# A change to a kernel

A Trainium2 kernel in Tile for eight cores. Each change is traced through the code before it is run; then its result is given, and at the end why.

## The inputs

From the reference program:

~~~python
D_MODEL = 2048
BATCH = 1
SEQ = 512
DEPTH = 1
MIX_WIDTH = D_MODEL
ATTN_WIDTH = MIX_WIDTH // 2
CONV_WIDTH = MIX_WIDTH - ATTN_WIDTH
N_HEADS = 8
HEAD_DIM = ATTN_WIDTH // N_HEADS
QK_DIM = HEAD_DIM // 2
CONV_K = 3
D_FF = ((8 * D_MODEL + 3 * 256 - 1) // (3 * 256)) * 256
N_BUCKETS = 32
MAX_DISTANCE = 128
Q_BLOCK = 128
NORM_EPS = 1e-6
SUBLN_EPS = 1e-5
IN_COLS = 3 * ATTN_WIDTH + 3 * CONV_WIDTH
kernel_name = "hybrid_diffattn_shortconv_sandwich"
_drawn_inputs = setup_float32
def setup_float32(seed: int = 0) -> dict:
    key = jax.random.key(0)
    ks = jax.random.split(key, 20)
    f32 = jnp.float32
    nrm = lambda k, shape, s: jax.random.normal(k, shape, f32) * s
    gain = lambda k, shape: 1.0 + 0.05 * jax.random.normal(k, shape, f32)
    return {
        "x": jax.random.normal(ks[0], (BATCH, SEQ, D_MODEL), f32),
        "w_in": nrm(ks[1], (DEPTH, D_MODEL, IN_COLS), D_MODEL ** -0.5),
        "w_out": nrm(ks[2], (DEPTH, MIX_WIDTH, D_MODEL), MIX_WIDTH ** -0.5),
        "lambda_q1": nrm(ks[3], (DEPTH, QK_DIM), 0.1),
        "lambda_k1": nrm(ks[4], (DEPTH, QK_DIM), 0.1),
        "lambda_q2": nrm(ks[5], (DEPTH, QK_DIM), 0.1),
        "lambda_k2": nrm(ks[6], (DEPTH, QK_DIM), 0.1),
        "subln_gain": gain(ks[7], (DEPTH, HEAD_DIM)),
        "conv_w": nrm(ks[8], (DEPTH, CONV_K, CONV_WIDTH), CONV_K ** -0.5),
        "conv_norm_gain": gain(ks[9], (DEPTH, CONV_WIDTH)),
        "rel_bias": nrm(ks[10], (N_BUCKETS, N_HEADS), 0.5),
        "w_gate": nrm(ks[11], (DEPTH, D_MODEL, D_FF), D_MODEL ** -0.5),
        "w_up": nrm(ks[12], (DEPTH, D_MODEL, D_FF), D_MODEL ** -0.5),
        "w_down": nrm(ks[13], (DEPTH, D_FF, D_MODEL), D_FF ** -0.5),
        "norm_mix_pre": gain(ks[14], (DEPTH, D_MODEL)),
        "norm_mix_post": gain(ks[15], (DEPTH, D_MODEL)),
        "norm_ffn_pre": gain(ks[16], (DEPTH, D_MODEL)),
        "norm_ffn_post": gain(ks[17], (DEPTH, D_MODEL)),
    }
def setup_float32(seed=0):
    import zlib
    import numpy as np
    out = dict(_drawn_inputs(seed))
    spreads = {}
    factors = {'lambda_q1': 3.938, 'lambda_k1': 2.858, 'lambda_q2': 8.0}
    for name, (base, spread) in spreads.items():
        noise = np.random.default_rng([zlib.crc32(name.encode()), seed]).standard_normal(out[name].shape)
        drawn = base * np.exp(spread * noise) if base else spread * noise
        out[name] = __import__('jax').numpy.asarray(drawn.astype(out[name].dtype))
    for name, factor in factors.items():
        out[name] = (out[name] * factor).astype(out[name].dtype)
    return out
def setup_inputs():
    return {k: jnp.asarray(v).astype(jnp.bfloat16) for k, v in setup_float32(0).items()}
~~~

## The kernel

This version passes the check below.

~~~python
import math
import numpy as np
import ml_dtypes
import concourse.bass as bass
from concourse import mybir
BF = mybir.dt.bfloat16
F32 = mybir.dt.float32
ALU = mybir.AluOpType
ACT = mybir.ActivationFunctionType
AX = mybir.AxisListType
NOSYNC = mybir.DependencyInfo(mybir.DependencyClass.NoSync, mybir.DependencyReason.DATA)
SYNC = mybir.DependencyInfo(mybir.DependencyClass.Sync, mybir.DependencyReason.DATA)
GROUPS = [list(range(8))]
ALL = ("core_a", "core_b", "hbm")
D = 2048
S = 512
P = 128
KT = D // P
FF = 704
NEG = -1e30
def input_shard_spec():
    return {
        "w_gate": (None, None, ALL),
        "w_up": (None, None, ALL),
        "w_down": (None, ALL, None),
        "conv_w": (None, None, ALL),
        "conv_norm_gain": (None, ALL),
    }
def _bucket(n):
    n = max(n, 0)
    if n < 16:
        return n
    v = np.float32(np.log(np.float32(n) / np.float32(16.0))) / np.float32(math.log(8.0)) * np.float32(16.0)
    return min(16 + int(v), 31)
def kernel(tc, ins, outs):
    nc = tc.nc
    out = outs[0]
    ident_np = np.eye(P, dtype=np.float32)
    anti_np = ident_np[::-1].copy()
    sel_np = np.zeros((P, 2, 32), np.float32)
    for r in range(8):
        for a in range(16):
            for h in range(2):
                sel_np[r * 16 + a, h, h * 16 + a] = 1.0
    cb_np = np.concatenate([anti_np, sel_np.reshape(P, 64), np.ones((P, P), np.float32)], axis=1)
    bsel_np = np.zeros((P, P), np.float32)
    for i in range(P):
        for j in range(P):
            if i % 16 == j % 16:
                bsel_np[i, j] = 1.0
    oh_np = np.zeros((33, 384), np.float32)
    for m in range(384):
        dist = 255 - m
        if dist >= 0:
            oh_np[_bucket(dist), m] = 1.0
        else:
            oh_np[32, m] = 1.0
    id_d = nc.inline_tensor(ident_np.astype(ml_dtypes.bfloat16), name="idf")
    cb_d = nc.inline_tensor(cb_np.astype(ml_dtypes.bfloat16), name="cbf")
    bsel_d = nc.inline_tensor(bsel_np, name="bsel")
    oh_d = nc.inline_tensor(oh_np.astype(ml_dtypes.bfloat16), name="onehot")
    bias_d = nc.dram_tensor("bias_scratch", [1, 384], BF)
    x, w_in, w_out = ins["x"], ins["w_in"], ins["w_out"]
    import contextlib
    with contextlib.ExitStack() as st:
        cp = st.enter_context(tc.sbuf_pool(name="cp", bufs=1))
        wk = st.enter_context(tc.sbuf_pool(name="wk", bufs=2))
        ps = st.enter_context(tc.psum_pool(name="ps", bufs=4))
        def bank(name, dtype=F32):
            return ps.tile([P, 512 if dtype == F32 else 1024], dtype, name=name, tag="ps", bufs=4)
        def acc(name):
            return ps.tile([P, 512], F32, name=name, tag="acc", bufs=4)
        chain = []
        def wload(dst, src, depth=2):
            d = nc.sync.dma_start(out=dst, in_=src)
            if len(chain) >= depth:
                tc.add_manual_dep(d.ins, chain[-depth].ins.name, SYNC, reason="bound the loads in flight")
            chain.append(d)
        def gain(nm):
            g = cp.tile([P, 256], BF, name="g_" + nm)
            src = ins[nm][0, :].rearrange("(q o f) -> q o f", q=8, o=1)
            nc.sync.dma_start(out=g[:], in_=src.broadcast_to([8, 16, 256]))
            return g
        nc.scalar.preload_act_table_set("natural_log_exp_and_others")
        ident = cp.tile([P, P], BF, name="ident")
        nc.sync.dma_start(out=ident[:], in_=id_d[:])
        ident = ident[:]
        g16 = cp.tile([KT, P], BF, name="g16")
        nc.scalar.dma_start(out=g16[:], in_=ins["norm_mix_pre"][0, :].rearrange("(k p) -> k p", p=P))
        xn = cp.tile([P, 4, D], BF, name="xn", tag="rs")
        def load_x(t, c0=0, c1=D):
            if t < 2:
                nc.sync.dma_start(out=xn[:, t, c0:c1], in_=x[0, t * P:(t + 1) * P, c0:c1])
            else:
                wload(xn[:, t, c0:c1], x[0, t * P:(t + 1) * P, c0:c1])
        load_x(0, 0, 1024)
        load_x(0, 1024, D)
        load_x(1)
        spid = nc.sync.partition_id()
        gpid = nc.gpsimd.partition_id()
        cb = cp.tile([P, 320], BF, name="cb")
        nc.scalar.dma_start(out=cb[:], in_=cb_d[:])
        anti, sel, ones = cb[:, 0:128], cb[:, 128:192], cb[:, 192:320]
        wi = cp.tile([P, 6, KT, 128], BF, name="wi", tag="big")
        def load_wi(i, k0, k1):
            src = w_in[0, k0 * P:k1 * P, bass.ds(spid * 128 + 1024 * i, 128)]
            wload(wi[:, i, k0:k1, :], src.rearrange("(k p) f -> p k f", p=P))
        for k0 in (0, 8):
            for i in (0, 1, 2):
                load_wi(i, k0, k0 + 8)
        load_x(2)
        load_x(3)
        for k0 in (0, 8):
            for i in (4, 5, 3):
                load_wi(i, k0, k0 + 8)
        oh = cp.tile([33, 384], BF, name="oh")
        nc.scalar.dma_start(out=oh[:], in_=oh_d[:])
        rb = cp.tile([33, 1], BF, name="rb")
        nc.vector.memset(rb[:], NEG)
        nc.gpsimd.dma_start(out=rb[0:32, :], in_=ins["rel_bias"][:, bass.ds(gpid, 1)])
        lamt = cp.tile([P, 4, 64], BF, name="lamt")
        for i, nm in enumerate(("lambda_q1", "lambda_k1", "lambda_q2", "lambda_k2")):
            nc.gpsimd.dma_start(out=lamt[:, i, :], in_=ins[nm].broadcast_to([P, 64]))
        cw = cp.tile([P, 3], BF, name="cw")
        nc.gpsimd.dma_start(out=cw[:], in_=ins["conv_w"][0].rearrange("k c -> c k"))
        cg = cp.tile([P, 1], BF, name="cg")
        nc.gpsimd.dma_start(out=cg[:], in_=ins["conv_norm_gain"].rearrange("o c -> c o"))
        sg = cp.tile([P, 1], BF, name="sg")
        nc.gpsimd.dma_start(out=sg[:], in_=ins["subln_gain"].rearrange("o c -> c o"))
        xt = cp.tile([P, 4, 256], BF, name="xt")
        for t in range(4):
            src = x[0, bass.ds(spid * 16 + t * 128, 16), :]
            nc.sync.dma_start(out=xt[:, t, :], in_=src.rearrange("a (q f) -> q a f", q=8))
        bsel = cp.tile([P, P], F32, name="bsel")
        nc.sync.dma_start(out=bsel[:], in_=bsel_d[:])
        wo = cp.tile([P, 2, D], BF, name="wo")
        for i in range(2):
            wload(wo[:, i, :], w_out[0, bass.ds(spid * 128 + 1024 * i, 128), :])
        g_mix_post = gain("norm_mix_post")
        g_ffn_pre = gain("norm_ffn_pre")
        g_ffn_post = gain("norm_ffn_post")
        wg = cp.tile([P, KT, FF], BF, name="wg")
        wu = cp.tile([P, KT, FF], BF, name="wu")
        for c0, c1 in ((0, 256), (256, 512), (512, 704)):
            for k0 in range(0, KT, 8):
                for w_sb, nm in ((wg, "w_gate"), (wu, "w_up")):
                    src = ins[nm][0, k0 * P:(k0 + 8) * P, c0:c1]
                    wload(w_sb[:, k0:k0 + 8, c0:c1], src.rearrange("(k p) f -> p k f", p=P))
        warm = cp.tile([P, 512], BF, name="warm")
        nc.vector.memset(warm[:], 0.0)
        onesf = cp.tile([P, P], F32, name="onesf")
        nc.vector.memset(onesf[:], 1.0)
        nhalf = cp.tile([P, 1], F32, name="nhalf")
        nc.vector.memset(nhalf[:], -0.5)
        eps6 = cp.tile([P, 1], F32, name="eps6")
        nc.vector.memset(eps6[:], 1e-6)
        eps5 = cp.tile([P, 1], F32, name="eps5")
        nc.vector.memset(eps5[:], 1e-5)
        def rstd_act(ssq, n, eps, w=1, name="r"):
            ln = wk.tile([P, w], F32, name=name + "ln", bufs=2)
            nc.scalar.activation(ln[:], ssq, ACT.Ln, scale=1.0 / n, bias=eps[:, 0:1])
            r = wk.tile([P, w], F32, name=name + "rs", bufs=2)
            nc.scalar.activation(r[:], ln[:], ACT.Exp, scale=-0.5)
            return r
        def rstd_pow(ssq, n, eps, name="r"):
            ms = wk.tile([P, 1], F32, name=name + "ms", bufs=2)
            nc.vector.tensor_scalar(ms[:], ssq, 1.0 / n, eps, op0=ALU.mult, op1=ALU.add)
            r = wk.tile([P, 1], F32, name=name + "rs", bufs=2)
            nc.gpsimd.tensor_tensor(r[:], ms[:], nhalf[:], op=ALU.pow)
            return r
        def row_ssq(src, name):
            junk = wk.tile([P, 256], BF, name="junk", bufs=2)
            ss = wk.tile([P, 1], F32, name=name + "ss", bufs=2)
            nc.scalar.activation(junk[:], src, ACT.Square, accum_out=ss[:])
            pb = bank(name + "pb")
            nc.tensor.matmul(pb[:, 0:1], lhsT=bsel[:], rhs=ss[:], start=True, stop=True)
            return pb[:, 0:1]
        def send(cc, sem, dst, src, **pat):
            inc = cc.remote_dma_broadcast_einops(dst, src, remote_sem=sem, **pat)
            cc.wait_inc(sem, inc, acquire=[dst])
            return cc.last_trigger
        def sum_rows(rs, name):
            po = bank(name + "po")
            for h in range(2):
                for s in range(4):
                    q = 2 * s + h
                    nc.tensor.matmul(po[32 * s:32 * s + 32, 0:256], lhsT=sel[:, h * 32:(h + 1) * 32],
                                     rhs=rs[:, q * 256:(q + 1) * 256], start=(h == 0), stop=(h == 1),
                                     tile_position=(0, 32 * s), skip_group_check=True)
            return po
        hx = cp.tile([P, KT, S], BF, name="hx", tag="hx")
        h2 = cp.tile([P, 4, 8, 256], BF, name="h2")
        cr = cp.tile([8, S], F32, name="cr")
        bias_ps = bank("biasps")
        c0t = cp.tile([1, 1], F32, name="c0t")
        crow = cp.tile([1, 384], BF, name="crow")
        hank = cp.tile([P, 256], BF, name="hank")
        nlam = cp.tile([P, 1], F32, name="nlam")
        sg8 = cp.tile([P, 1], F32, name="sg8")
        cwf = cp.tile([P, 3], F32, name="cwf")
        cgf = cp.tile([P, 1], F32, name="cgf")
        def bias_table():
            nc.tensor.matmul(bias_ps[0:1, 0:384], lhsT=rb[:], rhs=oh[:], start=True, stop=True)
            nc.vector.tensor_copy(c0t[:], bias_ps[0:1, 0:1])
            nc.vector.tensor_scalar(crow[:], bias_ps[0:1, 0:384], c0t[:, 0:1], None, op0=ALU.subtract)
            src = crow[0:1, 0:384]
            src = bass.AP(src.tensor, src.offset, [src.ap[0], [1, P], [1, 256]])
            nc.gpsimd.dma_start(out=hank[:], in_=src)
        def small_values(after):
            lp = cp.tile([P, 2, 64], F32, name="lp")
            first = nc.vector.tensor_tensor(lp[:, 0, :], lamt[:, 0, :], lamt[:, 1, :], op=ALU.mult)
            nc.vector.tensor_tensor(lp[:, 1, :], lamt[:, 2, :], lamt[:, 3, :], op=ALU.mult)
            later(first, after)
            ls = cp.tile([P, 2], F32, name="ls")
            nc.vector.tensor_reduce(ls[:], lp[:], axis=AX.X, op=ALU.add)
            le = cp.tile([P, 2], F32, name="le")
            nc.scalar.activation(le[:], ls[:], ACT.Exp)
            nc.vector.scalar_tensor_tensor(nlam[:], le[:, 1:2], -0.2, le[:, 0:1], op0=ALU.add, op1=ALU.subtract)
            for i_ in (nc.vector.tensor_scalar(sg8[:], sg[:], 0.8, None, op0=ALU.mult),
                       nc.vector.tensor_copy(cwf[:], cw[:]), nc.vector.tensor_copy(cgf[:], cg[:])):
                later(i_, first)
        gT = cp.tile([P, KT], F32, name="gT")
        ss0 = cp.tile([P, 4], F32, name="ss0")
        ss4 = cp.tile([P, 2, 4], F32, name="ss4")
        R = cp.tile([P, S], F32, name="R")
        R2 = cp.tile([P, S], F32, name="R2")
        def xpose(t):
            ts_ = slice(t * P, (t + 1) * P)
            for k0, k1 in ((0, 5), (5, 10), (10, 16)):
                n = (k1 - k0) * P
                pt = bank("xpt", BF)
                for k in range(k0, k1):
                    nc.tensor.transpose(pt[:, (k - k0) * P:(k - k0 + 1) * P], xn[:, t, k * P:(k + 1) * P], ident)
                if k0 == 10:
                    for k in range(k0, k1):
                        last = nc.scalar.activation(hx[:, k, ts_], pt[:, (k - k0) * P:(k - k0 + 1) * P], ACT.Copy, scale=gT[:, k:k + 1])
                else:
                    nc.vector.tensor_tensor(hx[:, k0:k1, ts_], pt[:, 0:n].rearrange("p (k f) -> p k f", f=P),
                                            gT[:, k0:k1].rearrange("p (k o) -> p k o", o=1).broadcast_to([P, k1 - k0, P]), op=ALU.mult)
            return last
        def later(ins_, after):
            tc.add_manual_dep(ins_.ins, after.ins.name, NOSYNC, reason="keep the order")
        def xstat_task(t):
            for j in range(4):
                junk = wk.tile([P, 512], BF, name="xjunk2", bufs=2)
                nc.scalar.activation(junk[:], xn[:, t, j * 512:(j + 1) * 512], ACT.Square, accum_out=ss4[:, t - 2, j:j + 1])
                yield 1.2
            nc.vector.tensor_reduce(ss0[:, t:t + 1], ss4[:, t - 2, :], axis=AX.X, op=ALU.add)
            mark(("ss", t), 0.3)
            yield 0.3
        def xrms_task():
            yield has(("ss", 2), ("ss", 3))
            xrms(1)
        def xstat(t, after):
            junk = wk.tile([P, D], BF, name="xjunk", tag="mp", bufs=2)
            sq = nc.scalar.activation(junk[:], xn[:, t, :], ACT.Square, accum_out=ss0[:, t:t + 1])
            later(sq, after)
        def xrms(g):
            sl = slice(g * 256, g * 256 + 256)
            dgs = wk.tile([P, 256], F32, name="dgs", bufs=1)
            for i in range(2):
                last = nc.vector.tensor_scalar(dgs[:, i * P:(i + 1) * P], ident, ss0[:, 2 * g + i:2 * g + i + 1], None, op0=ALU.mult)
            pr = bank("xr")
            nc.tensor.matmul(pr[:, 0:256], lhsT=onesf[:], rhs=dgs[:], start=True, stop=True)
            ln = wk.tile([P, 256], F32, name="xln", bufs=1)
            nc.scalar.activation(ln[:], pr[:, 0:256], ACT.Ln, scale=1.0 / D, bias=eps6[:, 0:1])
            nc.scalar.activation(R[:, sl], ln[:], ACT.Exp, scale=-0.5)
            nc.scalar.activation(R2[:, sl], ln[:], ACT.Exp, scale=-1.0)
            return last
        def mov(h, t0, nt, kt):
            q, b = divmod(kt, 2)
            off = b * 128 + q * 16
            if h is hx:
                return h[:, kt, t0 * P:(t0 + nt) * P]
            return h[:, t0:t0 + nt, :, off:off + 16]
        qT = cp.tile([P, S], BF, name="qT")
        kT = cp.tile([P, S], BF, name="kT")
        v = cp.tile([P, 4, P], BF, name="v")
        u = cp.tile([P, 2 + S], F32, name="u")
        nc.vector.memset(u[:, 0:2], 0.0)
        aT = cp.tile([P, 4, P], BF, name="aT")
        cT = cp.tile([P, 4, P], BF, name="cT")
        class Plan:
            def __init__(self):
                self.now, self.side, self.n = 0.0, [], 0
            def add(self, gen, delay=0.0):
                self.side.append([self.now + delay, self.n, gen])
                self.n += 1
            def step(self, e):
                before = self.now
                try:
                    d = next(e[2])
                    if callable(d):
                        e[0] = d
                    else:
                        e[0] = self.now + d
                except StopIteration:
                    self.side.remove(e)
            def ready(self, e):
                return e[0]() if callable(e[0]) else e[0] <= self.now
            def run_ready(self):
                while True:
                    r = [e for e in self.side if self.ready(e)]
                    if not r:
                        return
                    self.step(min(r, key=lambda e: e[1]))
            def dense(self, fn, cost):
                self.run_ready()
                fn()
                self.now += cost
            def until(self, cond):
                self.run_ready()
                while not cond():
                    times = [e[0] for e in self.side if not callable(e[0])]
                    assert times, "nothing left to wait for"
                    self.now = max(self.now, min(times))
                    self.run_ready()
        plan = Plan()
        done = {}
        def has(*keys):
            return lambda: all(done.get(k, 1e9) <= plan.now for k in keys)
        def mark(key, delay=0.0):
            done[key] = plan.now + delay
        def wake(delay):
            def g():
                yield delay
            plan.add(g())
        COL = 1 / 1950.0
        def mm_units(units, n):
            for u in units:
                plan.dense(u, n * COL)
        def pieces(p_of, ws, t0, nt, kn):
            n = nt * P
            def unit(i, p_, k0):
                for kt in range(k0, k0 + kn):
                    nc.tensor.matmul(p_, lhsT=wi[:, i, kt, :], rhs=mov(hx, t0, nt, kt), start=(kt == 0 and i not in (1, 5)), stop=(kt == KT - 1), skip_group_check=True)
            for k0 in range(0, KT, 8):
                for i in ws:
                    for k in range(k0, k0 + 8, kn):
                        yield lambda i=i, k=k: unit(i, p_of[i], k)
        def proj_qkv(t0, nt, kn=8):
            n = nt * P
            sl = slice(t0 * P, t0 * P + n)
            qk, pv = acc("pqk"), acc("pv")
            p_of = {0: qk[:, 0:n], 1: qk[:, 256:256 + n], 2: pv[:, 0:n]}
            for fn in pieces(p_of, (0, 1, 2), t0, nt, kn):
                yield fn, kn * n * COL
            nc.vector.scalar_tensor_tensor(qT[:, sl], p_of[0], 0.125, R[:, sl], op0=ALU.mult, op1=ALU.mult)
            nc.vector.tensor_tensor(kT[:, sl], p_of[1], R[:, sl], op=ALU.mult)
            vT = wk.tile([P, 256], BF, name="vT", bufs=2)
            nc.vector.tensor_tensor(vT[:, 0:n], p_of[2], R[:, sl], op=ALU.mult)
            def vtask():
                yield 1.2
                pt = bank("vpt", BF)
                for i in range(nt):
                    nc.tensor.transpose(pt[:, i * P:(i + 1) * P], vT[:, i * P:(i + 1) * P], ident)
                nc.vector.tensor_copy(v[:, t0:t0 + nt, :], pt[:, 0:n])
                mark(("qkv", t0 // 2))
            plan.add(vtask())
        def proj_conv(t0, nt, kn=8):
            n = nt * P
            g = t0 // 2
            o = t0 * P
            sl = slice(o, o + n)
            ch, pg = acc("pch"), acc("pgb")
            p_of = {4: ch[:, 0:n], 5: ch[:, 256:256 + n], 3: pg[:, 0:n]}
            for j, fn in enumerate(pieces(p_of, (4, 5, 3), t0, nt, kn)):
                if j == 5 * 8 // kn:
                    gc = wk.tile([P, 256], F32, name="gc", bufs=2)
                    nc.vector.tensor_tensor(gc[:, 0:n], p_of[4], R2[:, sl], op=ALU.mult)
                    nc.vector.tensor_tensor(u[:, 2 + o:2 + o + n], p_of[5], gc[:, 0:n], op=ALU.mult)
                    y = wk.tile([P, 256], F32, name="y", bufs=2)
                    nc.vector.tensor_scalar(y[:, 0:n], u[:, 2 + o:2 + o + n], cwf[:, 2:3], None, op0=ALU.mult)
                    nc.vector.scalar_tensor_tensor(y[:, 0:n], u[:, 1 + o:1 + o + n], cwf[:, 1:2], y[:, 0:n], op0=ALU.mult, op1=ALU.add)
                    nc.vector.scalar_tensor_tensor(y[:, 0:n], u[:, o:o + n], cwf[:, 0:1], y[:, 0:n], op0=ALU.mult, op1=ALU.add)
                    nc.gpsimd.tensor_tensor(y[:, 0:n], y[:, 0:n], R[:, sl], op=ALU.mult)
                yield fn, kn * n * COL
            c = wk.tile([P, 256], F32, name="c", bufs=2)
            nc.vector.tensor_tensor(c[:, 0:n], p_of[3], y[:, 0:n], op=ALU.mult)
            c2 = wk.tile([P, 256], BF, name="c2", bufs=2)
            nc.scalar.activation(c2[:, 0:n], c[:, 0:n], ACT.Square)
            def task():
                yield 1.3
                pss = bank("pss")
                nc.tensor.matmul(pss[0:1, 0:n], lhsT=ones[:, 0:1], rhs=c2[:, 0:n], start=True, stop=True)
                css = wk.tile([1, 256], F32, name="css", bufs=2)
                nc.scalar.copy(css[:, 0:n], pss[0:1, 0:n])
                send(c1, sem_c[g], cr[:, o:o + n], css[:, 0:n], repeat="R p f -> S (R p) f")
                yield 2.6
                pr = bank("pr")
                nc.tensor.matmul(pr[:, 0:n], lhsT=onesf[0:8, :], rhs=cr[:, o:o + n], start=True, stop=True)
                rr = rstd_act(pr[:, 0:n], 1024, eps6, w=256, name="c")
                nc.vector.scalar_tensor_tensor(cT[:, t0:t0 + nt, :].rearrange("p t f -> p (t f)"), c[:, 0:n], cgf[:, 0:1], rr[:, 0:n], op0=ALU.mult, op1=ALU.mult)
                mark(("c", g), 2.0)
                yield 2.0
            plan.add(task())
        def attention(t):
            yield has(("qkv", t // 2))
            nk = (t + 1) * P
            qs = slice(t * P, (t + 1) * P)
            lo = max(t - 1, 0) * P
            bw = nk - lo
            s_ = [bank("s0"), bank("s1")]
            for c in range(2):
                cs = slice(64 * c, 64 * c + 64)
                nc.tensor.matmul(s_[c][:, 0:nk], lhsT=qT[cs, qs], rhs=kT[cs, 0:nk], start=True, stop=False, skip_group_check=True)
            for c in range(2):
                nc.tensor.matmul(s_[c][:, lo:nk], lhsT=anti, rhs=hank[:, 256 - bw:256], start=False, stop=True, skip_group_check=True)
            nm = wk.tile([P, 2], F32, name="nm", bufs=3)
            sm = wk.tile([P, 2], F32, name="sm", bufs=3)
            pe = wk.tile([P, 2, 512], BF, name="pe", bufs=2)
            for c in range(2):
                nc.vector.tensor_reduce(nm[:, c:c + 1], s_[c][:, 0:nk], axis=AX.X, op=ALU.max, negate=True)
                nc.scalar.activation(pe[:, c, 0:nk], s_[c][:, 0:nk], ACT.Exp, bias=nm[:, c:c + 1], accum_out=sm[:, c:c + 1])
            r = wk.tile([P, 2], F32, name="rcp", bufs=3)
            nc.vector.reciprocal(r[:], sm[:])
            f1 = wk.tile([P, 1], F32, name="f1", bufs=3)
            nc.vector.scalar_tensor_tensor(f1[:], nlam[:], sm[:, 0:1], r[:, 1:2], op0=ALU.mult, op1=ALU.mult)
            dg = wk.tile([P, P], BF, name="dg", bufs=2)
            nc.vector.tensor_scalar(dg[:], ident, f1[:, 0:1], None, op0=ALU.mult)
            yield 2.6 + 2.2 * nk / 1000
            pw = bank("pw")
            for kt in range(t + 1):
                ks = slice(kt * P, (kt + 1) * P)
                nc.tensor.matmul(pw[:, ks], lhsT=pe[:, 0, ks], rhs=ident, start=True, stop=False)
                nc.tensor.matmul(pw[:, ks], lhsT=pe[:, 1, ks], rhs=dg[:], start=False, stop=True)
            wT = wk.tile([P, 512], BF, name="wT", bufs=2)
            nc.scalar.copy(wT[:, 0:nk], pw[:, 0:nk])
            yield 0.6 + nk / 1200
            po = bank("po")
            for kt in range(t + 1):
                nc.tensor.matmul(po[:, 0:P], lhsT=wT[:, kt * P:(kt + 1) * P], rhs=v[:, kt, :], start=(kt == 0), stop=(kt == t))
            o = wk.tile([P, P], F32, name="o", bufs=2)
            nc.vector.tensor_scalar(o[:], po[:, 0:P], r[:, 0:1], None, op0=ALU.mult)
            junk = wk.tile([P, P], BF, name="junka", bufs=2)
            ss = wk.tile([P, 1], F32, name="ass", bufs=3)
            nc.scalar.activation(junk[:], o[:], ACT.Square, accum_out=ss[:])
            rr = rstd_act(ss[:], P, eps5, name="a")
            ob = wk.tile([P, P], BF, name="ob", bufs=2)
            nc.vector.tensor_scalar(ob[:], o[:], rr[:, 0:1], None, op0=ALU.mult)
            yield 2.6
            pt = bank("apt", BF)
            nc.tensor.transpose(pt[:, 0:P], ob[:], ident)
            nc.scalar.activation(aT[:, t, :], pt[:, 0:P], ACT.Copy, scale=sg8[:, 0:1])
            mark(("a", t), 0.6)
            yield 0.6
        x1 = cp.tile([P, 4, 256], F32, name="x1")
        def row_post(po, g, base, dst, name):
            junk = wk.tile([P, 256], BF, name="junk", bufs=2)
            ss = wk.tile([P, 1], F32, name=name + "ss", bufs=2)
            nc.scalar.activation(junk[:], po, ACT.Square, accum_out=ss[:])
            yield 0.8
            pb = bank(name + "pb")
            nc.tensor.matmul(pb[:, 0:1], lhsT=bsel[:], rhs=ss[:], start=True, stop=True)
            r = rstd_pow(pb[:, 0:1], D, 1e-6, name=name)
            tmp = wk.tile([P, 256], F32, name="tmp", bufs=2)
            nc.vector.scalar_tensor_tensor(tmp[:], po, r[:, 0:1], g[:], op0=ALU.mult, op1=ALU.mult)
            nc.vector.tensor_tensor(dst, tmp[:], base, op=ALU.add)
        def mix(t):
            yield has(("a", t), ("c", t // 2))
            mp = wk.tile([P, D], BF, name="mp", tag="mp", bufs=2)
            pm = []
            for n in range(4):
                pm.append(bank("pm"))
                for i, l in ((0, aT), (1, cT)):
                    nc.tensor.matmul(pm[n][:], lhsT=l[:, t, :], rhs=wo[:, i, n * 512:(n + 1) * 512], start=(i == 0), stop=(i == 1))
                eng = nc.vector.tensor_copy if n % 2 else nc.scalar.copy
                eng(mp[:, n * 512:(n + 1) * 512], pm[n][:])
            plan.now += 8 * 512 * COL
            send(c1, sem_m[t], rs[:, t, :], mp[:], rearrange="R (S a) f -> S (R a) f")
            yield 4.2
            po = sum_rows(rs[:, t, :], "m")
            plan.now += 0.3
            yield 0.0
            yield from row_post(po[:, 0:256], g_mix_post, xt[:, t, :], x1[:, t, :], "nm_")
            junk = wk.tile([P, 256], BF, name="junk", bufs=2)
            ss = wk.tile([P, 1], F32, name="n2ss", bufs=2)
            nc.scalar.activation(junk[:], x1[:, t, :], ACT.Square, accum_out=ss[:])
            yield 3.2
            pb = bank("n2pb")
            nc.tensor.matmul(pb[:, 0:1], lhsT=bsel[:], rhs=ss[:], start=True, stop=True)
            r = rstd_pow(pb[:, 0:1], D, 1e-6, name="n2_")
            hn = wk.tile([P, 256], BF, name="hn", bufs=2)
            nc.vector.scalar_tensor_tensor(hn[:], x1[:, t, :], r[:, 0:1], g_ffn_pre[:], op0=ALU.mult, op1=ALU.mult)
            yield 2.2
            pt = bank("n2pt", BF)
            for b in range(2):
                nc.tensor.transpose(pt[:, b * P:(b + 1) * P], hn[:, b * P:(b + 1) * P], ident)
            hT = wk.tile([P, 256], BF, name="hT", bufs=4)
            nc.vector.tensor_copy(hT[:], pt[:, 0:256])
            send(c1, sem_h[t], h2[:, t], hT[:], repeat="R p f -> S p R f")
            mark(("h2", t), 3.2)
            yield 3.2
        hf = cp.tile([P, 6, S], BF, name="hf")
        def ffn_up(t0, nt):
            n = nt * P
            sl = slice(t0 * P, t0 * P + n)
            def unit(m, p_, w_sb, kts):
                ms = slice(m * P, (m + 1) * P)
                for kt in kts:
                    nc.tensor.matmul(p_[:, 0:n], lhsT=w_sb[:, kt, ms], rhs=mov(h2, t0, nt, kt), start=(kt == 0), stop=(kt == KT - 1))
            for m in range(5):
                pg, pu = acc("pg"), acc("pu")
                for w_sb, p_ in ((wg, pg), (wu, pu)):
                    for k0 in range(0, KT, 4):
                        plan.dense(lambda: unit(m, p_, w_sb, range(k0, k0 + 4)), 4 * n * COL)
                sv = wk.tile([P, 256], BF, name="sv", bufs=3)
                nc.scalar.activation(sv[:, 0:n], pg[:, 0:n], ACT.Silu)
                nc.vector.tensor_tensor(hf[:, m, sl], pu[:, 0:n], sv[:, 0:n], op=ALU.mult)
            pg, pu = acc("pg"), acc("pu")
            def unit2(kts):
                for kt in kts:
                    nc.tensor.matmul(pg[0:64, 0:n], lhsT=wg[:, kt, 640:704], rhs=mov(h2, t0, nt, kt), start=(kt == 0), stop=(kt == KT - 1), tile_position=(0, 0), skip_group_check=True)
                    nc.tensor.matmul(pu[64:128, 0:n], lhsT=wu[:, kt, 640:704], rhs=mov(h2, t0, nt, kt), start=(kt == 0), stop=(kt == KT - 1), tile_position=(0, 64), skip_group_check=True)
            plan.dense(lambda: unit2(range(KT)), 16 * n * COL)
            sv = wk.tile([P, 256], BF, name="sv", bufs=3)
            nc.scalar.activation(sv[64:128, 0:n], pg[0:64, 0:n], ACT.Silu)
            nc.vector.tensor_tensor(hf[0:64, 5, sl], pu[64:128, 0:n], sv[64:128, 0:n], op=ALU.mult)
            nc.vector.tensor_tensor(hf[64:128, 5, sl], pu[64:128, 0:n], sv[64:128, 0:n], op=ALU.mult)
        def down(t):
            ts_ = slice(t * P, (t + 1) * P)
            fp = wk.tile([P, D], BF, name="fp", tag="mp", bufs=2)
            pd = [acc("pd") for _ in range(4)]
            def full(n):
                for k in range(5):
                    nc.tensor.matmul(pd[n][:], lhsT=hf[:, k, ts_], rhs=wd[:, k, n * 512:(n + 1) * 512], start=(k == 0), stop=False, skip_group_check=True)
            def half(n):
                for m in (n, n + 2):
                    hs = slice(0, 64) if m < 2 else slice(64, 128)
                    nc.tensor.matmul(pd[m][:], lhsT=hf[hs, 5, ts_], rhs=wdl[hs, n * 512:(n + 1) * 512], start=False, stop=True, skip_group_check=True)
            for n in (0, 2, 1, 3):
                plan.dense(lambda: full(n), 5 * 512 * COL)
                if n >= 2:
                    plan.dense(lambda: half(n - 2), 512 * COL)
                    for m, eng in ((n - 2, nc.scalar.copy), (n, nc.vector.tensor_copy)):
                        eng(fp[:, m * 512:(m + 1) * 512], pd[m][:])
            send(c2, sem_f[t], rs2[:, t, :], fp[:], rearrange="R (S a) f -> S (R a) f")
            plan.add(down_post(t))
        def down_post(t):
            yield 4.2
            po = sum_rows(rs2[:, t, :], "f")
            plan.now += 0.3
            ob = wk.tile([P, 256], BF, name="outb", bufs=2)
            yield from row_post(po[:, 0:256], g_ffn_post, x1[:, t, :], ob[:], "nf_")
            send(c2, sem_o[t], ev[:, t], ob[:], repeat="R (q a) f -> S (R a) (q f)", sizes={"q": 8})
            nc.sync.dma_start(out=out[0, t * P:(t + 1) * P, :], in_=ev[:, t])
        order = st.enter_context(tc.manual_schedule(engines={mybir.EngineType.PE}))
        pw_ = bank("warm")
        for _ in range(7):
            nc.tensor.matmul(pw_[:], lhsT=warm[:, 0:P], rhs=warm[:], start=True, stop=True)
        gps = bank("gps", BF)
        nc.tensor.transpose(gps[:, 0:KT], g16[:], ident[0:KT, 0:KT])
        nc.vector.tensor_copy(gT[:], gps[:, 0:KT])
        xpose(0)
        last = xpose(1)
        bias_table()
        xstat(0, last)
        xstat(1, last)
        plan.now = 7.0
        for j, (fn, cost) in enumerate(proj_qkv(0, 2)):
            plan.now = max(plan.now, 6.6 + 1.456 * j)
            if j == 3:
                last = xrms(0)
                small_values(last)
            plan.dense(fn, cost)
        plan.add(attention(0))
        plan.add(attention(1))
        plan.until(lambda: plan.now > 16.0)
        xpose(2)
        xpose(3)
        plan.now += 2.1
        plan.add(xstat_task(2))
        plan.add(xstat_task(3))
        plan.add(xrms_task())
        rs = cp.tile([P, 4, D], BF, name="rs", tag="rs")
        cc1 = tc.collective(replica_groups=GROUPS, shared_outs=[rs[:], h2[:], cr[:]], sems=10)
        c1 = cc1.__enter__()
        sem_c, sem_m, sem_h = c1.sems[0:2], c1.sems[2:6], c1.sems[6:10]
        conv0, qkv1 = proj_conv(0, 2), proj_qkv(2, 2, kn=4)
        j, left = 0, True
        while j < 6 or left:
            if j < 6 and (plan.now >= 18.0 + 1.456 * j or not left):
                fn, cost = next(conv0)
                j += 1
            else:
                nx = next(qkv1, None)
                if nx is None:
                    left = False
                    continue
                fn, cost = nx
            plan.dense(fn, cost)
            if j == 6:
                j = 7
                assert next(conv0, None) is None
        plan.add(mix(0))
        plan.add(mix(1))
        plan.add(attention(2))
        plan.add(attention(3))
        for fn, cost in proj_conv(2, 2, kn=4):
            plan.dense(fn, cost)
        plan.add(mix(2))
        plan.add(mix(3))
        plan.until(has(("h2", 0), ("h2", 1)))
        ffn_up(0, 2)
        plan.until(has(("h2", 2), ("h2", 3)))
        cc1.__exit__(None, None, None)
        wda = cp.tile([P, 5 * D + 1024], BF, name="wda", tag="big")
        wd = wda[:, 0:5 * D].rearrange("p (k f) -> p k f", k=5)
        wdl = wda[:, 5 * D:]
        wload(wdl[0:64, :], ins["w_down"][0, 640:704, 0:1024])
        wload(wdl[64:128, :], ins["w_down"][0, 640:704, 1024:2048])
        for k in range(5):
            wload(wd[:, k, :], ins["w_down"][0, k * P:(k + 1) * P, :])
        rs2 = rs
        ev = cp.tile([P, 4, D], BF, name="ev", tag="hx")
        cc2 = tc.collective(replica_groups=GROUPS, shared_outs=[rs2[:], ev[:]], sems=8)
        c2 = cc2.__enter__()
        sem_f, sem_o = c2.sems[0:4], c2.sems[4:8]
        down(0)
        down(1)
        ffn_up(2, 2)
        down(2)
        down(3)
        plan.until(lambda: not plan.side)
        cc2.__exit__(None, None, None)
~~~

## The check

Each version is built for the chip and then run in the instruction-level simulator with its race detector on. The run must end, and the outputs must be finite and agree with the reference within bounds. A version can fail by a data race, a semaphore race, a deadlock, NaN or inf, wrong values, a read of memory that it has not written, or a refusal by the build. The simulator fills memory that was never written with NaN and refuses most reads of bytes that still belong to an earlier tile. Tile gives a tile its slot at its first write; tiles of one tag take their slots in the order in which the code first writes them, while other ready work may be reordered; a deadlock over slots is found when the kernel is built.

## Change 1, to the kernel above

~~~diff
--- before.py
+++ after.py
@@ -110,8 +110,8 @@
                 load_wi(i, k0, k0 + 8)
         load_x(2)
         load_x(3)
-        for k0 in (0, 8):
-            for i in (4, 5, 3):
+        for i in (4, 5, 3):
+            for k0 in (0, 8):
                 load_wi(i, k0, k0 + 8)
         oh = cp.tile([33, 384], BF, name="oh")
         nc.scalar.dma_start(out=oh[:], in_=oh_d[:])
@@ -141,11 +141,12 @@
         g_ffn_post = gain("norm_ffn_post")
         wg = cp.tile([P, KT, FF], BF, name="wg")
         wu = cp.tile([P, KT, FF], BF, name="wu")
-        for c0, c1 in ((0, 256), (256, 512), (512, 704)):
-            for k0 in range(0, KT, 8):
+        for c0, c1 in ((0, 384), (384, 704)):
+            held = len(chain)
+            for k0 in range(0, KT, 4):
                 for w_sb, nm in ((wg, "w_gate"), (wu, "w_up")):
-                    src = ins[nm][0, k0 * P:(k0 + 8) * P, c0:c1]
-                    wload(w_sb[:, k0:k0 + 8, c0:c1], src.rearrange("(k p) f -> p k f", p=P))
+                    src = ins[nm][0, k0 * P:(k0 + 4) * P, c0:c1]
+                    wload(w_sb[:, k0:k0 + 4, c0:c1], src.rearrange("(k p) f -> p k f", p=P))
         warm = cp.tile([P, 512], BF, name="warm")
         nc.vector.memset(warm[:], 0.0)
         onesf = cp.tile([P, P], F32, name="onesf")
@@ -329,11 +330,11 @@
         def mm_units(units, n):
             for u in units:
                 plan.dense(u, n * COL)
-        def pieces(p_of, ws, t0, nt, kn):
+        def pieces(p_of, ws, t0, nt, kn, share=()):
             n = nt * P
             def unit(i, p_, k0):
                 for kt in range(k0, k0 + kn):
-                    nc.tensor.matmul(p_, lhsT=wi[:, i, kt, :], rhs=mov(hx, t0, nt, kt), start=(kt == 0 and i not in (1, 5)), stop=(kt == KT - 1), skip_group_check=True)
+                    nc.tensor.matmul(p_, lhsT=wi[:, i, kt, :], rhs=mov(hx, t0, nt, kt), start=(kt == 0 and i not in share), stop=(kt == KT - 1), skip_group_check=True)
             for k0 in range(0, KT, 8):
                 for i in ws:
                     for k in range(k0, k0 + 8, kn):
@@ -343,7 +344,7 @@
             sl = slice(t0 * P, t0 * P + n)
             qk, pv = acc("pqk"), acc("pv")
             p_of = {0: qk[:, 0:n], 1: qk[:, 256:256 + n], 2: pv[:, 0:n]}
-            for fn in pieces(p_of, (0, 1, 2), t0, nt, kn):
+            for fn in pieces(p_of, (0, 1, 2), t0, nt, kn, share=(1,)):
                 yield fn, kn * n * COL
             nc.vector.scalar_tensor_tensor(qT[:, sl], p_of[0], 0.125, R[:, sl], op0=ALU.mult, op1=ALU.mult)
             nc.vector.tensor_tensor(kT[:, sl], p_of[1], R[:, sl], op=ALU.mult)
@@ -357,42 +358,42 @@
                 nc.vector.tensor_copy(v[:, t0:t0 + nt, :], pt[:, 0:n])
                 mark(("qkv", t0 // 2))
             plan.add(vtask())
-        def proj_conv(t0, nt, kn=8):
-            n = nt * P
-            g = t0 // 2
-            o = t0 * P
-            sl = slice(o, o + n)
-            ch, pg = acc("pch"), acc("pgb")
-            p_of = {4: ch[:, 0:n], 5: ch[:, 256:256 + n], 3: pg[:, 0:n]}
-            for j, fn in enumerate(pieces(p_of, (4, 5, 3), t0, nt, kn)):
-                if j == 5 * 8 // kn:
-                    gc = wk.tile([P, 256], F32, name="gc", bufs=2)
-                    nc.vector.tensor_tensor(gc[:, 0:n], p_of[4], R2[:, sl], op=ALU.mult)
-                    nc.vector.tensor_tensor(u[:, 2 + o:2 + o + n], p_of[5], gc[:, 0:n], op=ALU.mult)
-                    y = wk.tile([P, 256], F32, name="y", bufs=2)
-                    nc.vector.tensor_scalar(y[:, 0:n], u[:, 2 + o:2 + o + n], cwf[:, 2:3], None, op0=ALU.mult)
-                    nc.vector.scalar_tensor_tensor(y[:, 0:n], u[:, 1 + o:1 + o + n], cwf[:, 1:2], y[:, 0:n], op0=ALU.mult, op1=ALU.add)
-                    nc.vector.scalar_tensor_tensor(y[:, 0:n], u[:, o:o + n], cwf[:, 0:1], y[:, 0:n], op0=ALU.mult, op1=ALU.add)
-                    nc.gpsimd.tensor_tensor(y[:, 0:n], y[:, 0:n], R[:, sl], op=ALU.mult)
-                yield fn, kn * n * COL
-            c = wk.tile([P, 256], F32, name="c", bufs=2)
-            nc.vector.tensor_tensor(c[:, 0:n], p_of[3], y[:, 0:n], op=ALU.mult)
-            c2 = wk.tile([P, 256], BF, name="c2", bufs=2)
-            nc.scalar.activation(c2[:, 0:n], c[:, 0:n], ACT.Square)
+        def proj_conv():
+            pc, ph, pg = acc("pgc"), acc("phc"), acc("pgb")
+            p_of = {4: pc[:], 5: ph[:], 3: pg[:]}
+            gc = wk.tile([P, S], F32, name="gc", bufs=1)
+            y = wk.tile([P, S], F32, name="y", bufs=1)
+            for i in (4, 5, 3):
+                for fn in pieces(p_of, (i,), 0, 4, 4):
+                    yield fn, 4 * S * COL
+                if i == 4:
+                    nc.vector.tensor_tensor(gc[:], pc[:], R2[:], op=ALU.mult)
+                elif i == 5:
+                    nc.vector.tensor_tensor(u[:, 2:], ph[:], gc[:], op=ALU.mult)
+                    nc.vector.tensor_scalar(y[:], u[:, 2:], cwf[:, 2:3], None, op0=ALU.mult)
+                    nc.vector.scalar_tensor_tensor(y[:], u[:, 1:1 + S], cwf[:, 1:2], y[:], op0=ALU.mult, op1=ALU.add)
+                    nc.vector.scalar_tensor_tensor(y[:], u[:, 0:S], cwf[:, 0:1], y[:], op0=ALU.mult, op1=ALU.add)
+                    nc.vector.tensor_tensor(y[:], y[:], R[:], op=ALU.mult)
+            c = wk.tile([P, S], F32, name="c", bufs=1)
+            nc.vector.tensor_tensor(c[:], pg[:], y[:], op=ALU.mult)
+            c2 = wk.tile([P, S], BF, name="c2", bufs=1)
+            nc.scalar.activation(c2[:], c[:], ACT.Square)
             def task():
-                yield 1.3
+                yield 1.6
                 pss = bank("pss")
-                nc.tensor.matmul(pss[0:1, 0:n], lhsT=ones[:, 0:1], rhs=c2[:, 0:n], start=True, stop=True)
-                css = wk.tile([1, 256], F32, name="css", bufs=2)
-                nc.scalar.copy(css[:, 0:n], pss[0:1, 0:n])
-                send(c1, sem_c[g], cr[:, o:o + n], css[:, 0:n], repeat="R p f -> S (R p) f")
-                yield 2.6
+                nc.tensor.matmul(pss[0:1, :], lhsT=ones[:, 0:1], rhs=c2[:], start=True, stop=True)
+                css = wk.tile([1, S], F32, name="css", bufs=1)
+                nc.scalar.copy(css[:], pss[0:1, :])
+                send(c1, sem_c, cr[:], css[:], repeat="R p f -> S (R p) f")
+                yield 3.4
                 pr = bank("pr")
-                nc.tensor.matmul(pr[:, 0:n], lhsT=onesf[0:8, :], rhs=cr[:, o:o + n], start=True, stop=True)
-                rr = rstd_act(pr[:, 0:n], 1024, eps6, w=256, name="c")
-                nc.vector.scalar_tensor_tensor(cT[:, t0:t0 + nt, :].rearrange("p t f -> p (t f)"), c[:, 0:n], cgf[:, 0:1], rr[:, 0:n], op0=ALU.mult, op1=ALU.mult)
-                mark(("c", g), 2.0)
-                yield 2.0
+                nc.tensor.matmul(pr[:], lhsT=onesf[0:8, :], rhs=cr[:], start=True, stop=True)
+                for g in range(2):
+                    sl = slice(256 * g, 256 * g + 256)
+                    rr = rstd_act(pr[:, sl], 1024, eps6, w=256, name="c")
+                    nc.vector.scalar_tensor_tensor(cT[:, 2 * g:2 * g + 2, :].rearrange("p t f -> p (t f)"), c[:, sl], cgf[:, 0:1], rr[:], op0=ALU.mult, op1=ALU.mult)
+                    mark(("c", g), 2.2 + g)
+                yield 2.2
             plan.add(task())
         def attention(t):
             yield has(("qkv", t // 2))
@@ -445,17 +446,18 @@
             mark(("a", t), 0.6)
             yield 0.6
         x1 = cp.tile([P, 4, 256], F32, name="x1")
+        xss = cp.tile([P, 4], F32, name="xss")
         def row_post(po, g, base, dst, name):
+            mg = wk.tile([P, 256], F32, name="tmp", bufs=2)
+            ss = wk.tile([P, 1], F32, name=name + "ss", bufs=2)
             junk = wk.tile([P, 256], BF, name="junk", bufs=2)
-            ss = wk.tile([P, 1], F32, name=name + "ss", bufs=2)
             nc.scalar.activation(junk[:], po, ACT.Square, accum_out=ss[:])
+            nc.vector.tensor_tensor(mg[:], po, g[:], op=ALU.mult)
             yield 0.8
             pb = bank(name + "pb")
             nc.tensor.matmul(pb[:, 0:1], lhsT=bsel[:], rhs=ss[:], start=True, stop=True)
             r = rstd_pow(pb[:, 0:1], D, 1e-6, name=name)
-            tmp = wk.tile([P, 256], F32, name="tmp", bufs=2)
-            nc.vector.scalar_tensor_tensor(tmp[:], po, r[:, 0:1], g[:], op0=ALU.mult, op1=ALU.mult)
-            nc.vector.tensor_tensor(dst, tmp[:], base, op=ALU.add)
+            nc.vector.scalar_tensor_tensor(dst, mg[:], r[:, 0:1], base, op0=ALU.mult, op1=ALU.add)
         def mix(t):
             yield has(("a", t), ("c", t // 2))
             mp = wk.tile([P, D], BF, name="mp", tag="mp", bufs=2)
@@ -468,26 +470,40 @@
                 eng(mp[:, n * 512:(n + 1) * 512], pm[n][:])
             plan.now += 8 * 512 * COL
             send(c1, sem_m[t], rs[:, t, :], mp[:], rearrange="R (S a) f -> S (R a) f")
+            st_ = wk.tile([P, 4], F32, name="mst", bufs=2)
+            junk = wk.tile([P, 256], BF, name="junk", bufs=2)
+            nc.scalar.activation(junk[:], xt[:, t, :], ACT.Square, accum_out=st_[:, 3:4])
             yield 4.2
-            po = sum_rows(rs[:, t, :], "m")
+            po = sum_rows(rs[:, t, :], "m")[:, 0:256]
             plan.now += 0.3
-            yield 0.0
-            yield from row_post(po[:, 0:256], g_mix_post, xt[:, t, :], x1[:, t, :], "nm_")
+            mg = wk.tile([P, 256], F32, name="tmp", bufs=2)
             junk = wk.tile([P, 256], BF, name="junk", bufs=2)
-            ss = wk.tile([P, 1], F32, name="n2ss", bufs=2)
-            nc.scalar.activation(junk[:], x1[:, t, :], ACT.Square, accum_out=ss[:])
+            nc.scalar.activation(junk[:], po, ACT.Square, accum_out=st_[:, 0:1])
+            nc.vector.tensor_tensor(mg[:], po, g_mix_post[:], op=ALU.mult)
+            junk = wk.tile([P, 256], BF, name="junk", bufs=2)
+            nc.scalar.activation(junk[:], mg[:], ACT.Square, accum_out=st_[:, 2:3])
+            junk = wk.tile([P, 256], F32, name="junkv", bufs=2)
+            nc.vector.tensor_tensor_reduce(junk[:], xt[:, t, :], mg[:], 2.0, 0.0, ALU.mult, ALU.add, st_[:, 1:2])
+            yield 1.6
+            pb = bank("n2pb")
+            nc.tensor.matmul(pb[:, 0:4], lhsT=bsel[:], rhs=st_[:], start=True, stop=True)
+            r1 = rstd_pow(pb[:, 0:1], D, 1e-6, name="n1_")
+            nc.vector.scalar_tensor_tensor(x1[:, t, :], mg[:], r1[:, 0:1], xt[:, t, :], op0=ALU.mult, op1=ALU.add)
+            q1 = wk.tile([P, 1], F32, name="q1", bufs=2)
+            nc.vector.scalar_tensor_tensor(q1[:], r1[:], pb[:, 2:3], pb[:, 1:2], op0=ALU.mult, op1=ALU.add)
+            q2 = wk.tile([P, 1], F32, name="q2", bufs=2)
+            nc.vector.scalar_tensor_tensor(q2[:], r1[:], q1[:, 0:1], pb[:, 3:4], op0=ALU.mult, op1=ALU.add)
+            r2 = rstd_pow(q2[:], D, 1e-6, name="n2_")
+            hn = wk.tile([P, 256], BF, name="hn", bufs=2)
+            nc.vector.scalar_tensor_tensor(hn[:], x1[:, t, :], r2[:, 0:1], g_ffn_pre[:], op0=ALU.mult, op1=ALU.mult)
             yield 3.2
-            pb = bank("n2pb")
-            nc.tensor.matmul(pb[:, 0:1], lhsT=bsel[:], rhs=ss[:], start=True, stop=True)
-            r = rstd_pow(pb[:, 0:1], D, 1e-6, name="n2_")
-            hn = wk.tile([P, 256], BF, name="hn", bufs=2)
-            nc.vector.scalar_tensor_tensor(hn[:], x1[:, t, :], r[:, 0:1], g_ffn_pre[:], op0=ALU.mult, op1=ALU.mult)
-            yield 2.2
             pt = bank("n2pt", BF)
             for b in range(2):
                 nc.tensor.transpose(pt[:, b * P:(b + 1) * P], hn[:, b * P:(b + 1) * P], ident)
             hT = wk.tile([P, 256], BF, name="hT", bufs=4)
-            nc.vector.tensor_copy(hT[:], pt[:, 0:256])
+            cpy = nc.vector.tensor_copy(hT[:], pt[:, 0:256])
+            if t == 1:
+                tc.add_manual_dep(chain[held].ins, cpy.ins.name, SYNC, reason="the gather goes first")
             send(c1, sem_h[t], h2[:, t], hT[:], repeat="R p f -> S p R f")
             mark(("h2", t), 3.2)
             yield 3.2
@@ -573,33 +589,20 @@
         plan.add(xstat_task(3))
         plan.add(xrms_task())
         rs = cp.tile([P, 4, D], BF, name="rs", tag="rs")
-        cc1 = tc.collective(replica_groups=GROUPS, shared_outs=[rs[:], h2[:], cr[:]], sems=10)
+        cc1 = tc.collective(replica_groups=GROUPS, shared_outs=[rs[:], h2[:], cr[:]], sems=9)
         c1 = cc1.__enter__()
-        sem_c, sem_m, sem_h = c1.sems[0:2], c1.sems[2:6], c1.sems[6:10]
-        conv0, qkv1 = proj_conv(0, 2), proj_qkv(2, 2, kn=4)
-        j, left = 0, True
-        while j < 6 or left:
-            if j < 6 and (plan.now >= 18.0 + 1.456 * j or not left):
-                fn, cost = next(conv0)
-                j += 1
-            else:
-                nx = next(qkv1, None)
-                if nx is None:
-                    left = False
-                    continue
-                fn, cost = nx
+        sem_c, sem_m, sem_h = c1.sems[0], c1.sems[1:5], c1.sems[5:9]
+        for j, (fn, cost) in enumerate(proj_conv()):
+            if j % 2 == 0:
+                plan.run_ready()
+                plan.now = max(plan.now, 20.2 + 1.456 * (j // 2))
             plan.dense(fn, cost)
-            if j == 6:
-                j = 7
-                assert next(conv0, None) is None
-        plan.add(mix(0))
-        plan.add(mix(1))
+        for t in range(4):
+            plan.add(mix(t))
+        for fn, cost in proj_qkv(2, 2, kn=4):
+            plan.dense(fn, cost)
         plan.add(attention(2))
         plan.add(attention(3))
-        for fn, cost in proj_conv(2, 2, kn=4):
-            plan.dense(fn, cost)
-        plan.add(mix(2))
-        plan.add(mix(3))
         plan.until(has(("h2", 0), ("h2", 1)))
         ffn_up(0, 2)
         plan.until(has(("h2", 2), ("h2", 3)))
~~~

### Trace

1. The hunks, in order.
- `wi` loads for groups 4, 5, 3 go group by group instead of half by half.
- `wg`/`wu` load in column ranges 0:384 and 384:704, four k-tiles at a time, and `held = len(chain)` is recorded per range.
- `pieces` takes `share`, replacing the fixed pair (1, 5); `proj_qkv` passes `share=(1,)`.
- `proj_conv` becomes one pass over all 512 columns, with three "acc" banks, `gc`, `y`, `c`, `c2` of width S with `bufs=1`, and one `cr` exchange.
- `xss` is added; `row_post` multiplies by the gain early.
- `mix` computes four sums in `st_`, one `bsel` matmul, then `r1`, `q1`, `q2`, `r2`; its copy for t=1 gets an edge to `chain[held]`.
- The driver opens 9 semaphores, runs conv first, then `proj_qkv(2, 2)`, and adds the four mixes after conv.

2. `wi` loads. Six loads cover i in 4, 5, 3 and k 0:8, 8:16, the same bytes as before. Nothing is lost.

3. `wg`/`wu` loads. For k0 = 0, 4, 8, 12 each slice is `k0:k0 + 4`, and 384 + 320 = 704. All of both tiles is written. After the loop `held` indexes the first load of columns 384:704. Could its edge on `cpy` make a cycle? `cpy` in `mix(1)` needs the `n2pt` transposes, `hn`, `x1`, and `wo`. `wo` is loaded earlier in `chain`, so it waits only on still earlier loads. The PE order puts the `mix(1)` transposes before `ffn_up(0, 2)`, because `plan.until(has(("h2", 0), ("h2", 1)))` precedes it. The next `wload` calls come after `cc1.__exit__`. The printed dependencies hold no cycle; how the builder treats an edge to a later instruction is not printed.

4. Accumulation starts. Groups 4, 5 and 3 now have their own banks, `pgc`, `phc`, `pgb`, each 512 fp32 wide, exactly 2 KiB. With `share=()` the kt=0 matmul has `start=True` in each. In `proj_qkv`, group 1 shares `pqk` with group 0, whose kt=0 unit is issued first and clears the bank's bits, so group 1 overwrites as the Trainium skill's PSUM page allows for disjoint columns.

5. "acc" slots. First writes in order: pqk 0, pv 1, pgc 2, phc 3, pgb takes 0, the second pqk 1, the second pv 2. Slot 0 is freed by the reads for `qT` and `kT`, slot 1 by `vT`, slot 2 by the `gc` multiply. None of these readers waits on the later tile.

6. The new wide reads. `nc.vector.tensor_tensor(gc[:], pc[:], R2[:], op=ALU.mult)` reads `R2` columns 0:512. `xrms(0)` writes 0:256. Columns 256:512 come from `xrms(1)`, emitted only by `xrms_task` after `yield has(("ss", 2), ("ss", 3))`. The old code read `R2[:, sl]` per half. Is `xrms(1)` emitted before this multiply? The plan clock must be run.

7. Clock up to conv. In `proj_qkv(0, 2)` the last unit is j=5: 6.6 + 7.28 = 13.88, plus 8·256/1950 = 1.05, giving 14.93. `vtask` yields 1.2, so `until` moves now to 16.13, where `attention(0)` and `attention(1)` start. After `xpose(3)`, `plan.now += 2.1` gives 18.23. `xstat_task(2)`, `xstat_task(3)` and `xrms_task` are added at 18.23.

8. Conv loop. `pieces(p_of, (i,), 0, 4, 4)` yields four units per group, each costing 4·512/1950 = 1.05.
- j=0: `run_ready` at 18.23 emits the first square of each xstat task, next due 19.43. Now becomes 20.2; `dense` calls `run_ready`, which emits the second squares, next due 21.40. Now 21.25.
- j=1: at 21.25 only the attentions step. Now 22.30.
- j=2: at 22.30 the third squares are emitted, next due 23.50. The clamp is 21.66, without effect. Now 23.35.
- j=3: at 23.35 the xstat tasks are not due. Now 24.40.
- j=4: `for j, (fn, cost) in enumerate(proj_conv())` resumes the generator before the loop body. Leaving the `i == 4` pieces, it executes the `gc` multiply at once, before `plan.run_ready()`.

At that point the fourth square of each xstat task, the `tensor_reduce` and both `mark(("ss", t), 0.3)` calls have not been traced.

9. When `xrms(1)` arrives. j=4's `run_ready` at 24.40 emits the fourth squares, due 25.60; now 25.45. j=5 at 25.45 finds nothing from xstat; now 26.50. j=6 emits the reductions and marks at 26.80; now 27.55. j=7 at 27.55 emits `xrms(1)`. So it is traced three units after the multiply that needs its result.

10. Does anything repair the order? Dependencies follow the traced order: a read with no earlier write of those bytes has no producer, and the later `nc.scalar.activation(R2[:, sl], ln[:], ACT.Exp, scale=-1.0)` becomes a write after a read and must wait for it. `R2` is a `cp` tile with its own name and one buffer, and no other line writes columns 256:512. The multiply therefore reads never-written bytes, which the simulator fills with NaN, on every schedule. If the read were let through, the NaN would go into `gc` 256:512, then `u`, `y`, `c` and the `cr` exchange.

11. `R[:]` in the y multiply. It is emitted when j=8 is fetched, after `xrms(1)` at j=7. That read is in order.

12. `mix` algebra. `st_` columns are sums of po², 2·xt·mg, mg² and xt². `q1 = r1*pb2 + pb1` and `q2 = r1*q1 + pb3` give the sum of (xt + r1·mg)². Each instruction has at most one PSUM tensor input; the other PSUM operand of `q1` is a pointer scalar, which the skill's PSUM page does not count. `rstd_pow(q2[:], ...)` keeps GpSimd on SBUF. All four `st_` columns are written before the matmul. The operands raise no objection.

13. Semaphores. One for `sem_c`, slices 1:5 and 5:9: nine used, nine asked. `cr[:]` is sent once, 8 rows of 512, before `pr` reads it.

14. Weighing. The only certain fault found is the read of `R2[:, 256:512]` by the `gc` multiply, traced before `xrms(1)`; it does not depend on timing in the simulator, since the order is fixed at trace time. The forecast is a failure as a read of never-written memory; the same event could instead be reported as the NaN it delivers. The edge through `chain[held]` is a lesser risk.

Verdict before the run: it reads memory that it has not written, or goes out of bounds (chance of passing: 5 in 100).

### Result

The version read memory that it had not written, or went out of bounds.

~~~text
concourse.bass_interp.WorkerFailure: Worker process crashed during simulation: 1 (exit code 1), 2 (exit code 1), 3 (exit code 1), 4 (exit code 1), 5 (exit code 1), 6 (exit code 1), 7 (exit code 1), 8 (exit code 1)
Worker 1 raised RuntimeError: Attempt to read data for sbuf tensor R2_208 (id: 44) accessed memory that's partially uninitialized
(The other workers' errors are in this exception's `raised`, and on stderr.)
~~~

## Trying a fix

Steps 8 to 10 found it: `R2_208` is the `R2` tile, and the partially uninitialized bytes are columns 256:512, read by the `gc` multiply. That multiply must be traced after `xrms(1)`, so it moves to the `i == 5` branch.

~~~diff
--- before.py
+++ after.py
@@ -367,7 +367,6 @@
                 for fn in pieces(p_of, (i,), 0, 4, 4):
                     yield fn, 4 * S * COL
-                if i == 4:
+                if i == 5:
                     nc.vector.tensor_tensor(gc[:], pc[:], R2[:], op=ALU.mult)
-                elif i == 5:
                     nc.vector.tensor_tensor(u[:, 2:], ph[:], gc[:], op=ALU.mult)
                     nc.vector.tensor_scalar(y[:], u[:, 2:], cwf[:, 2:3], None, op0=ALU.mult)
~~~

The `i == 5` branch runs when j=8 is fetched, after j=7 has traced `xrms(1)`, so `R2` is fully written. `pgc` keeps its slot longer, but its next user, the second `pv`, comes after conv and the multiply does not need it. No space is added. The remaining risks are faults the first one hid, such as one in the rebuilt `mix` sums. Chance of passing: 84 in 100.

The patched version passed the check.

The run confirms that moving the `gc` multiply closes the refused read and that no second fault stopped the version; the patched version was not run on a chip. The patch cures the fault. The multiply is now traced after group 5's units, and the order still rests on the plan clock. Another place to mend is the `i == 4` branch: columns 0:256 could stay there and only 256:512 wait. The change's other hunks passed together, none tested alone.

## Why change 1 failed

The deciding rule is that Tile's dependencies follow the traced accesses: a read traced before its writer waits for nothing, and the later write waits for the read. Before the change the multiply read `R2[:, sl]`, and its second half was traced only in `proj_conv(2, 2)`, after the conv0 and qkv1 loop had drained.

By the code a chip would be harmed too: half of `gc` would be computed from leftover SBUF bytes (not run).

The trace in hindsight. The forecast before the first run was right. Steps 6 to 9 decided it by running the clock: fetching j=4 resumes the generator and traces the multiply, while `xrms(1)` is traced only at j=7, so the multiply precedes `xrms(1)`. Recounted, 14.93, 16.13, 18.23, 24.40, 26.80 and 27.55 all hold, as do four units per group and nine semaphores.

Step 3 left open how the builder treats an edge to a later instruction; the patched version keeps that edge and passed, so the check accepts it. Step 14 left open a NaN report instead; the result was a refused read.

To carry over. When a change widens a read or moves it, or moves its writer, in a hand-run schedule, find where the writer of every byte it reads is emitted, counting that a Python generator runs its post-yield lines when the next unit is fetched.
